# A change to a kernel

A Trainium2 kernel in raw Bass. Each change is traced through the code before it is run; then its result is given, and at the end why.

## The inputs

From the reference program:

~~~python
D_MODEL = 1024
BATCH = 1
SEQ = 256
DEPTH = 1
DA_HEADS = 8
DA_HEAD_DIM = 64
DA_V_DIM = 2 * DA_HEAD_DIM
DA_QK_W = DA_HEADS * 2 * DA_HEAD_DIM
DA_V_W = DA_HEADS * DA_V_DIM
Q_BLOCK = 128
DIL_PAIRS = ((128, 1), (512, 4), (2048, 16))
DIL_HEADS_PER_GROUP = 4
DIL_HEADS = DIL_HEADS_PER_GROUP * len(DIL_PAIRS)
DIL_HEAD_DIM = 64
DIL_W = DIL_HEADS * DIL_HEAD_DIM
DIL_OUT_W = DIL_HEADS_PER_GROUP * DIL_HEAD_DIM
N_BRANCH = 2
IN_COLS = 2 * DA_QK_W + DA_V_W + 3 * DIL_W + N_BRANCH * D_MODEL
ROPE_THETA = 500000.0
ROT_DIM = 16
D_FF = 2816
EPS = 1e-6
NEG = -1e30
N_META = 16
D_HY = 512
HY_GROUPS = 8
HY_SHORT = 3
HY_EMB = 33
HY_BANDS = (HY_EMB - 1) // 2
HY_FFN = 64
HY_TARGET = 1e-2
HY_DECAY_HI = 0.3
HY_DECAY_LO = 1.5
D_RG = 1024
RG_HEADS = 8
RG_HEAD_DIM = D_RG // RG_HEADS
RG_CONV = 4
RG_C = 8.0
PEER_HEADS = 8
N_KEYS = 128
N_EXPERTS = N_KEYS * N_KEYS
D_KEY = 256
D_HALF = D_KEY // 2
PEER_TOPK = 16
PEER_CHUNK = 16
D_IN = 3 * D_HY + 2 * D_RG + 2 * D_MODEL
def setup_inputs(seed=0):
    out = dict(first_inputs(seed))
    for name, value in second_inputs(seed + 1).items():
        if name != "x":
            out[name + "_2"] = value
    return out
def setup_inputs(seed=0):
    import zlib
    import numpy as np
    out = dict(_drawn_inputs(seed))
    spreads = {}
    factors = {'g_final_2': 8.287,
     'g_mix_2': 2.815,
     'b_gate_2': 7.675,
     'hy_conv_b_2': 2.895,
     'hy_b1_2': 2.889,
     'hy_freq_2': 8.0,
     'rg_gate_b_2': 27.47,
     'g_ffn_2': 30.728,
     'rg_conv_b_2': 6.03}
    for name, (base, spread) in spreads.items():
        noise = np.random.default_rng([zlib.crc32(name.encode()), seed]).standard_normal(out[name].shape)
        drawn = base * np.exp(spread * noise) if base else spread * noise
        out[name] = __import__('jax').numpy.asarray(drawn.astype(out[name].dtype))
    for name, factor in factors.items():
        out[name] = (out[name] * factor).astype(out[name].dtype)
    return out
~~~

## The kernel

This version passes the check below. Parts that the changes do not touch are left out, as marked.

~~~python
import math
from contextlib import ExitStack
import numpy as np
# ... lines 4 to 9 stand in the diff
ACT = mybir.ActivationFunctionType
AX = mybir.AxisListType
P = 128
D = 1024
KT = D // P
T = 256
NM = 16
L = T + NM
FF = 2816
FT = FF // P
EPS = 1e-6
DA_H = 8
DH = 64
DIL = ((1, 64), (4, 64), (16, 64))
DIL_H = 4
# ... lines 25 to 33 left out
RG_C = 8.0
PH = 8
# ... lines 36 to 41 stand in the diff
    ("out1", 8), ("ffn2", 3 * FT), ("rgx", 8), ("hyena", 12), ("rggate", 4), ("rgg", 8), ("gl", 16),
    ("hyout", 4), ("rgout", 8), ("out2", 8), ("wq", 16), ("keys", 2), ("experts", 2 * NK),
]
START, N_CHUNKS = {}, 0
for _name, _n in STAGES:
    START[_name] = N_CHUNKS
    N_CHUNKS += _n
# ... lines 49 to 56 left out
COL, N_COLS = {}, 0
# ... lines 58 to 66 left out
PI2 = float(np.float32(np.round((TWO_PI - PI1) * 2 ** 21) / 2 ** 21))
PI3 = float(np.float32(TWO_PI - PI1 - PI2))
# ... lines 69 to 76 stand in the diff
        x = sb("x", [P, KT, L])
        h = sb("h", [P, KT, L])
        sq = sb("sq", [P, KT, L])
# ... lines 80 to 82 left out
        stat = sb("stat", [P, 2, L])
        var, std, rstd = stat[:, 0, :], stat[:, 0, :], stat[:, 1, :]
# ... lines 85 to 90 stand in the diff
                self.base, self.at = base, at
            def take(self, *shape):
                n = int(np.prod(shape))
                piece = self.base[:, self.at:self.at + n]
                self.at += n
                assert self.at <= self.base.shape[1], (self.at, self.base.shape)
                if len(shape) == 2:
                    piece = piece.rearrange("p (a b) -> p a b", a=shape[0])
                if len(shape) == 3:
                    piece = piece.rearrange("p (a b c) -> p a b c", a=shape[0], b=shape[1])
                return piece
# ... lines 102 to 117 stand in the diff
        kfb, ksum, kdif = s.take(2, HY), s.take(3, HY), s.take(3, HY)
        s = Space(arena)
# ... lines 120 to 122 left out
        silu, act = s.take(2, T), s.take(2, T)
        first = s.at
# ... lines 125 to 128 left out
        mask = s.take(3, 2, T)
        da_p, da_a, da_t = s.take(2, 4, T), s.take(2, 2, T), s.take(2, T)
# ... lines 131 to 136 stand in the diff
        rgx = s.take(RT, L)
        xc = [s.take(RT, L), s.take(RT, T)]
# ... lines 139 to 157 left out
        ew = s.take(3, 2, PH * TOPK)
        io16 = s.take(TOPK)
# ... lines 160 to 165 stand in the diff
        dve_step = sem("dve_step")
        act_step = sem("act_step")
        sq_ready, ssq_ready, var_ready, std_ready = sem("sq_ready"), sem("ssq_ready"), sem("var_ready"), sem("std_ready")
        h_ready, x_ready = sem("h_ready"), sem("x_ready")
        flt_pe, flt_arg, flt_sin, flt_k = sem("flt_pe"), sem("flt_arg"), sem("flt_sin"), sem("flt_k")
# ... lines 171 to 176 stand in the diff
        da_turned, da_tcopied, da_out, ot_ready = sem("da_turned"), sem("da_tcopied"), sem("da_out"), sem("ot_ready")
        dl_scores, dl_nbias, dl_exp, dl_prob = sem("dl_scores"), sem("dl_nbias"), sem("dl_exp"), sem("dl_prob")
        dl_turned, dl_tcopied, dl_out, od_ready = sem("dl_turned"), sem("dl_tcopied"), sem("dl_out"), sem("od_ready")
        sub_sq, sub_sum, sub_var, sub_std, oa_ready = sem("sub_sq"), sem("sub_sum"), sem("sub_var"), sem("sub_std"), sem("oa_ready")
        sg_ready, merged_ready = sem("sg_ready"), sem("merged_ready")
        in2_copied, hy_conv, rg_conv, vx_ready = sem("in2_copied"), sem("hy_conv"), sem("rg_conv"), sem("vx_ready")
        vt_turned, vt_ready, spec_ready, ys_ready = sem("vt_turned"), sem("vt_ready"), sem("spec_ready"), sem("ys_ready")
        conv_out, hy_ready = sem("conv_out"), sem("hy_ready")
        rg_gated, rg_tanh, rg_den, rg_sqrt, rg_ready, decay_ready = (
            sem("rg_gated"), sem("rg_tanh"), sem("rg_den"), sem("rg_sqrt"), sem("rg_ready"), sem("decay_ready"))
        merged2_ready = sem("merged2_ready")
        lam_e, sp_ready = sem("lam_e"), sem("sp_ready")
        pq_copied, sc_out, sc_copied = sem("pq_copied"), sem("sc_out"), sem("sc_copied")
        cv_ready, ce_ready, ew_ready, ew_turned, ewt_ready = (
            sem("cv_ready"), sem("ce_ready"), sem("ew_ready"), sem("ew_turned"), sem("ewt_ready"))
# ... lines 192 to 198 stand in the diff
            return buf[:, k, NM:L]
        def ffn_up(base, j):
# ... lines 201 to 206 stand in the diff
            return base + (2 * NK - 1 if e == NK - 1 else 2 * e + 2)
        def tmp_spec(fn, n):
# ... lines 209 to 213 left out
        def gl_tile(pe, tile, m):
            pe.wait_ge(in2_copied, 5 * RT + RT + m - 1)
            tile(START["gl"] + m, ps[:, 4 + m % 2, 0:T], lambda k: real(h, k)).then_inc(chunk_done, 1)
        block = ctx.enter_context(nc.Block())
        @block.sync
        def _(sp):
# ... lines 220 to 243 stand in the diff
            def link(ins):
                steps[0] += 1
                ins.then_inc(act_step, 1)
                act_e.wait_ge(act_step, steps[0])
            A = nc.scalar.activation
            act_e.dma_start(cols[:], cols_d).then_inc(loaded_const, 16)
            act_e.dma_start(square[:], sq_d).then_inc(loaded_const, 16)
            act_e.dma_start(posi.bitcast(I32), pos_d).then_inc(loaded_const, 16)
            act_e.dma_start(x[:, :, 0:NM], meta_d).then_inc(loaded_const, 16)
            act_e.dma_start(zt[0:2 * HB + 1, :], zt_d).then_inc(loaded_const, 16)
            act_e.dma_start(w1[0:2 * HB + 1, :], w1_d).then_inc(loaded_const, 16)
            act_e.dma_start(w2[0:FW, :], w2_d).then_inc(loaded_const, 16)
            act_e.dma_start(w3[0:FW + 1, :], w3_d).then_inc(loaded_const, 16)
# ... lines 257 to 263 stand in the diff
                for k in range(KT):
                    A(sq[:, k, 0:w], src(k), ACT.Square).then_inc(sq_ready, 1)
# ... lines 266 to 274 stand in the diff
            for layer in range(2):
                act_e.wait_ge(flt_arg, layer + 1)
                A(hdn[0:FW, :], arg[0:FW, :], ACT.Sin).then_inc(flt_sin, 1)
            act_e.wait_ge(lam_sum, 1)
            A(small[:, 4:6], ps[:, 7, 0:2], ACT.Exp).then_inc(lam_exp, 1)
            act_e.wait_ge(lam_e, 1)
            A(small[:, 16:32], small[:, 32:48], ACT.Exp, scale=-1.0).then_inc(lam_exp, 1)
            def ffn(f, base):
# ... lines 283 to 297 stand in the diff
            act_e.wait_ge(x_ready, 8)
            squares(2, lambda k: real(x, k), T)
            root(2, T)
            for n in range(28):
# ... lines 302 to 304 left out
                A(raw[:, n % 2, :], ps[:, 4 + n % 2, 0:T], ACT.Copy).then_inc(raw_copied, 1)
            act_e.wait_ge(chunk_done, START["vd"])
            for b in range(4):
                A(va[:, b // 2, (b % 2) * 512:(b % 2 + 1) * 512], ps[:, b, :], ACT.Copy).then_inc(v_copied, 1)
# ... lines 309 to 317 left out
            def gate_copy(n):
                act_e.wait_ge(chunk_done, START["gates"] + n + 1)
                A(sg[:, n, :], ps[:, 4 + n % 2, 0:T], ACT.Copy).then_inc(gate_copied, 1)
            da_exps(0)
            for hd in range(DA_H):
# ... lines 323 to 328 left out
                A(da_at[:, hd % 2, :], ps[:, 6, :], ACT.Copy).then_inc(da_tcopied, 1)
                gate_copy(2 * hd + 1)
            for j in range(DIL_H):
# ... lines 332 to 338 left out
                A(dl_pt[:, :, :, :].rearrange("p a b c -> p a (b c)"), ps[:, 3:6, :], ACT.Copy).then_inc(dl_tcopied, 1)
            act_e.wait_ge(ssq_ready, 3)
            for hd in range(DA_H):
                act_e.wait_ge(ot_ready, hd + 1)
                A(sq[:, hd, 0:T], ot[:, hd, :], ACT.Square).then_inc(sub_sq, 1)
            A(sg[:, :, :], sg[:, :, :], ACT.Sigmoid).then_inc(sg_ready, 1)
# ... lines 345 to 356 stand in the diff
            root(5, T)
            act_e.wait_ge(x_ready, 24)
            act_e.wait_ge(loaded_const, 16 * N_CONST)
            squares(6, lambda k: x[:, k, :], L)
            root(6, L)
            for n in range(RT):
                act_e.wait_ge(chunk_done, START["rgx"] + n + 1)
                A(rgx[:, n, :], ps[:, 4 + n % 2, 0:L], ACT.Copy).then_inc(in2_copied, 1)
            for d in range(2):
                w = L if d == 0 else T
                for g, buf in ((0, r_g), (1, i_g)):
                    for t in range(RT):
                        n = (2 * d + g) * RT + t
                        act_e.wait_ge(rg_gated, n + 1)
                        A(buf[d][:, t, :], ps[:, 4 + n % 2, 0:w], ACT.Sigmoid, bias=col("rg_gate_b_2", n)).then_inc(in2_copied, 1)
            for n in range(3):
                act_e.wait_ge(vt_turned, n + 1)
                A(vt[0:LT[n][1], n, :], ps[0:LT[n][1], n, :], ACT.Copy).then_inc(vt_ready, 1)
            act_e.wait_ge(sp_ready, 2)
            act_e.wait_ge(in2_copied, RT + 4 * RT)
            for d in range(2):
                for t in range(RT):
                    A(m_g[d][:, t, :], r_g[d][:, t, :], ACT.Tanh, scale=small[:, 160 + 8 * d + t:161 + 8 * d + t]).then_inc(rg_tanh, 1)
            act_e.wait_ge(rg_tanh, 2 * RT)
            for d in range(2):
                for t in range(RT):
                    A(r_g[d][:, t, :], r_g[d][:, t, :], ACT.Exp, scale=small[:, 176 + 8 * d + t:177 + 8 * d + t]).then_inc(decay_ready, 1)
            for n in range(RT):
                act_e.wait_ge(chunk_done, START["rgg"] + n + 1)
                A(gg[:, n, :], ps[:, 4 + n % 2, 0:T], ACT.Gelu_apprx_tanh).then_inc(in2_copied, 1)
            for d in range(2):
                act_e.wait_ge(rg_den, d + 1)
                A(m_g[d][:, :, :], m_g[d][:, :, :], ACT.Sqrt).then_inc(rg_sqrt, 1)
            for n in range(16):
                act_e.wait_ge(chunk_done, START["gl"] + n + 1)
                A(sgl[:, n, :], ps[:, 4 + n % 2, 0:T], ACT.Sigmoid, bias=col("b_gate_2", n)).then_inc(in2_copied, 1)
# ... lines 393 to 398 stand in the diff
            for b in range(8):
                act_e.wait_ge(sc_out, b + 1)
# ... lines 401 to 406 stand in the diff
            act_e.wait_ge(ewt_ready, 3)
# ... lines 408 to 422 stand in the diff
            squares(8, lambda k: real(x, k), T)
            root(8, T)
        @block.vector
        def _(dve):
# ... lines 427 to 432 left out
            def mean_square(n, w, width=D, half=False):
                dve.wait_ge(ssq_ready, n + 1)
# ... lines 435 to 438 left out
            def norm_in(n, name, src, dst, w):
                mean_square(n, w)
                for k in range(KT):
                    V.scalar_tensor_tensor(dst(k), src(k), col(name, k), rstd[:, 0:w], ALU.mult, ALU.mult).then_inc(h_ready, 1)
            def norm_out(n, name, half):
                mean_square(n, T, half=half)
                for k in range(KT):
                    link(V.scalar_tensor_tensor(h[:, k, 0:T], acc(k), col(name, k), rstd[:, 0:T], ALU.mult, ALU.mult))
                    V.tensor_tensor(real(x, k), real(x, k), h[:, k, 0:T], ALU.add).then_inc(x_ready, 1)
            def reduce_angle(a, q):
                link(V.tensor_scalar(q, a, 1.0 / TWO_PI, ROUND, ALU.mult, ALU.add))
                link(V.tensor_scalar(q, q, -ROUND, None, ALU.add))
                link(V.scalar_tensor_tensor(a, q, -PI1, a, ALU.mult, ALU.add))
# ... lines 452 to 460 stand in the diff
            link(V.scalar_tensor_tensor(angq, ang, -1.0, ang, ALU.mult, ALU.min))
            link(V.tensor_scalar(angq, angq, math.pi / 2, None, ALU.add))
            V.tensor_scalar(ang, ang, col("rope_sign"), None, ALU.mult).then_inc(rope_arg, 2)
            for layer, b in enumerate(("hy_b1_2", "hy_b2_2")):
                dve.wait_ge(flt_pe, layer + 1)
                at = COL["hy_freq_2"] + layer
                link(V.tensor_scalar(arg[0:FW, :], ps[0:FW, 5, 0:L], cols[0:FW, COL[b]:COL[b] + 1], cols[0:FW, at:at + 1], ALU.add, ALU.mult))
                reduce_angle(arg[0:FW, :], turn[0:FW, :]).then_inc(flt_arg, 1)
            for n, (t0, tn) in enumerate(LT):
# ... lines 470 to 473 left out
                V.tensor_tensor(kdif[0:tn, n, :], kfb[0:tn, 0, :], kfb[0:tn, 1, :], ALU.subtract).then_inc(flt_k, 1)
# ... lines 475 to 497 left out
            link(V.scalar_tensor_tensor(pl, pl, 2.0, w, ALU.mult, ALU.add))
# ... lines 499 to 513 stand in the diff
            dve.wait_ge(rope_sin, 2)
# ... lines 515 to 543 left out
            for hd in range(DA_H):
# ... lines 545 to 547 left out
                if hd:
# ... lines 549 to 554 stand in the diff
                    dve.wait_ge(dl_turned, j)
                for g in range(3):
                    link(V.tensor_tensor(dl_p[:, g, :, :], ps[:, g, :].rearrange("p (q k) -> p q k", q=2), mask[:, g, :, :], ALU.add))
# ... lines 558 to 576 left out
            for n in range(KT):
                dve.wait_ge(chunk_done, START["proj_a"] + n + 1)
                link(V.tensor_tensor(rot[:, 0, :], acc(n), sg[:, 8 + n, :], ALU.mult))
                link(V.tensor_tensor(rot[:, 1, :], ps[:, 4 + n % 2, 0:T], sg[:, n, :], ALU.mult))
                V.tensor_tensor(merged[:, n, :], rot[:, 0, :], rot[:, 1, :], ALU.add).then_inc(merged_ready, 1)
# ... lines 582 to 587 stand in the diff
            for n in range(RT):
                dve.wait_ge(in2_copied, n + 1)
                for d in range(2):
                    w = [col("rg_conv_w_2", (4 * d + j) * RT + n) for j in range(4)]
                    dst = xc[d][:, n, :]
                    src = rgx[:, n, :] if d == 0 else rgx[:, n, NM:L]
                    link(V.tensor_scalar(dst, src, w[0], col("rg_conv_b_2", d * RT + n), ALU.mult, ALU.add))
# ... lines 595 to 602 left out
            for n in range(12):
                dve.wait_ge(chunk_done, START["hyena"] + n + 1)
                src = ps[:, 4 + n % 2, :]
# ... lines 606 to 609 left out
                V.scalar_tensor_tensor(hu[:, n, 0:L - 1], src[:, 1:L], w[2], hu[:, n, 0:L - 1], ALU.mult, ALU.add).then_inc(hy_conv, 1)
# ... lines 611 to 702 left out
            for n, dst in enumerate((e1t, e2t, gt)):
                dve.wait_ge(ew_turned, n + 1)
                V.tensor_copy(dst, ps[:, 4 + n, 0:T]).then_inc(ewt_ready, 1)
# ... lines 706 to 711 left out
            with dve.Fori(1, T // 8) as i:
                for m in range(8):
                    dve.wait_ge(g_token, i * 8 + (m - 7))
                    t = bass.ds(i * 8 + m, 1)
# ... lines 716 to 730 stand in the diff
            dve.wait_ge(x_ready, 40)
            norm_in(8, NORMS[8], lambda k: real(x, k), lambda k: real(h, k), T)
        @block.tensor
        def _(pe):
            M = nc.tensor.matmul
            def land(c):
                pe.wait_ge(landed[c % NS], 16 * (c // NS + 1))
            def tile(c, out, rhs, nk=KT, slot_cols=0):
                land(c)
# ... lines 740 to 745 stand in the diff
                for k in range(KT):
                    pe.wait_ge(sq_ready, KT * n + k + 1)
                    ins = M(ps[:, 6, 0:w], ones, sq[:, k, 0:w], start=(k == 0), stop=(k == KT - 1))
                ins.then_inc(ssq_ready, 1)
            pe.wait_ge(loaded_const, 16 * N_CONST)
            sums(0, T)
            pe.wait_ge(iota_ready, 1)
            M(ps[0:FW, 5, 0:L], w1[0:2 * HB + 1, :], zt[0:2 * HB + 1, :], start=True, stop=True).then_inc(flt_pe, 1)
            pe.wait_ge(flt_sin, 1)
            M(ps[0:FW, 5, 0:L], w2[0:FW, :], hdn[0:FW, :], start=True, stop=True).then_inc(flt_pe, 1)
# ... lines 756 to 763 left out
            for n, (f0, fn) in enumerate(LT):
                if n:
                    pe.wait_ge(flt_k, 6 + 2 * n)
                for d, src in ((0, ksum), (1, kdif)):
                    for m, (t0, tn) in enumerate(LT):
                        ins = M(ps[0:fn, 4 + d, :], dft[0:tn, m, d, f0:f0 + fn], src[0:tn, m, :], start=(m == 0), stop=(m == 2))
                ins.then_inc(flt_pe, 1)
            pe.wait_ge(flt_k, 12)
# ... lines 772 to 803 stand in the diff
            pe.wait_ge(h_ready, 16)
            def swap_tile(n):
# ... lines 806 to 810 left out
                M(ps[:, 6 + n % 2, 0:T], swap, raw[:, n % 2, :], start=True, stop=True).then_inc(swapped, 1)
            for n in range(28):
                if n >= 2:
                    pe.wait_ge(raw_copied, n - 1)
                tile(START["qk"] + n, ps[:, 4 + n % 2, 0:T], lambda k: real(h, k)).then_inc(chunk_done, 1)
# ... lines 816 to 863 left out
            for j in range(DIL_H):
# ... lines 865 to 883 left out
                for n in range(6):
                    g, kt = n // 2, n % 2
                    at = (DIL_H * g + j) * DH
# ... lines 887 to 900 left out
            for n in range(KT):
                if n >= 2:
                    pe.wait_ge(merged_ready, n - 1)
                tile(START["proj_a"] + n, ps[:, 4 + n % 2, 0:T], lambda k: oa[:, k, :]).then_inc(chunk_done, 1)
            pe.wait_ge(merged_ready, KT)
            for n in range(KT):
# ... lines 907 to 913 stand in the diff
            pe.wait_ge(h_ready, 32)
# ... lines 915 to 925 left out
            for d in range(2):
                w = L if d == 0 else T
                for g in range(2):
                    c = START["rggate"] + 2 * d + g
                    land(c)
                    for t in range(RT):
# ... lines 932 to 934 left out
                        M(ps[:, 4 + n % 2, 0:w], ring[:, c % NS, t * P:(t + 1) * P], xc[d][:, t, :], start=True, stop=True).then_inc(rg_gated, 1)
# ... lines 936 to 988 left out
            for n in range(16):
                if n >= 2:
                    pe.wait_ge(pq_copied, n - 1)
                tile(START["wq"] + n, ps[:, 4 + n % 2, 0:T], lambda k: real(h, k)).then_inc(chunk_done, 1)
# ... lines 993 to 1010 left out
            def token(ready, m):
                pe.wait_ge(ab_ready, ready)
                M(ps[:, 4 + m // 4, (m % 4) * P:(m % 4 + 1) * P], sel_b[:, m, :], sel_a[:, m, :], start=True, stop=True).then_inc(g_token, 1)
            for m in range(8):
                token(m + 1, m)
            with pe.Fori(1, T // 8) as i:
                for m in range(8):
                    if m % 4 == 0:
                        pe.wait_ge(g_copied, i * 2 + (m // 4 - 1))
# ... lines 1020 to 1049 stand in the diff
    return w.reshape(k // P, P, n // t, t).transpose(2, 1, 0, 3).reshape(n // t, P, -1)
def _by_row(w):
    return w.reshape(w.shape[0] // P, P, w.shape[1])
def _stream(i):
    def lagged(first, second):
        out = [first[0]]
# ... lines 1056 to 1058 left out
    def mlp(gu, down):
        up = _by_tile(gu)
# ... lines 1061 to 1108 left out
def _constants():
# ... lines 1110 to 1124 left out
    mask = []
    for dil, half in DIL:
# ... lines 1127 to 1132 left out
    sq = np.stack([np.eye(P, dtype=f32), swap, np.ones((P, P), f32)], 1)
# ... lines 1134 to 1157 left out
~~~

## The check

Each version is built for the chip and then run in the instruction-level simulator with its race detector on. The run must end, and the outputs must be finite and agree with the reference within bounds. A version can fail by a data race, a semaphore race, a deadlock, NaN or inf, wrong values, a read of memory that it has not written, or a refusal by the build. The simulator fills memory that was never written with NaN and refuses most reads of bytes that still belong to an earlier tile. The race detector takes semaphore waits and drains, with what follows from them, as order. Queue order serves between TensorE's matmuls and transposes, except in the row-tile case below; on another engine it does not order a compute instruction's write after an earlier compute instruction's read, whatever the distance. It also counts as data races, when nothing orders them, two engines on one PSUM bank and 32-partition quadrant, reads included; two matmuls from different row tiles of one tiling mode into one bank and quadrant; and two Pool instructions in which different Q7 cores both read or both write the same 16 partitions, the cores being counted from each operand's start partition. A wait on an engine's compute instruction covers its earlier compute instructions. Most reads of SBUF or PSUM bytes last written under another tensor's name are refused, padding included.

## Change 1, to the kernel above

~~~diff
--- before.py
+++ after.py
@@ -4,6 +4,7 @@
 import concourse.bass as bass
 from concourse import mybir
 F32 = mybir.dt.float32
+F32R = mybir.dt.float32r
 I32 = mybir.dt.int32
 U32 = mybir.dt.uint32
 ALU = mybir.AluOpType
@@ -36,6 +37,8 @@
 NK = 128
 TOPK = 16
 NS = 6
+NX = 3
+NW = 3
 CW = 1024
 STAGES = [
     ("ffn1", 3 * FT), ("qk", 28), ("va", KT), ("vd", KT), ("gates", 16), ("proj_b", 2), ("proj_a", 8),
@@ -69,8 +72,12 @@
 PI_IN = 3.1415925
 def build(nc, x_d, meta_d, pos_d, stream_d, cols_d, w1_d, w2_d, w3_d, zt_d, decay_d, dft_d, idft_d, mask_d, sq_d, out_d):
     with ExitStack() as ctx:
+        place = {}
         def sb(name, shape, dt=F32):
+            place[name] = -(-nc.sbuf_base // 32) * 32
             return ctx.enter_context(nc.sbuf_tensor(name, shape, dt))
+        def over(name, under, at, shape):
+            return nc.alloc_sbuf_tensor_at(name, shape, dtype=F32R, offset=place[under] + 4 * at)
         def sem(name):
             return ctx.enter_context(nc.semaphore(name))
         ring = sb("ring", [P, NS, CW])
@@ -85,6 +92,11 @@
         small = sb("small", [P, 256])
         arena = sb("arena", [P, NK * T])
         aux = sb("aux", [P, 6240])
+        FFN_AT, FFN_N = 9984, NW * 2 * CW + 2 * KT * T + 4 * T
+        ffn_split = over("ffn_split", "arena", FFN_AT, [P, FFN_N])
+        peer_hi = over("peer_hi", "ring", NX * CW, [P, NW, CW])
+        peer_split = over("peer_split", "aux", 0, [P, NW * CW + 4 * T])
+        peer_h = over("peer_h_hi", "sq", 0, [P, KT, L]), over("peer_h_lo", "h", 0, [P, KT, L])
         ps = ctx.enter_context(nc.psum_tensor("ps", [P, 8, 512], F32))
         class Space:
             def __init__(self, base, at=0):
@@ -102,16 +114,24 @@
         def col(name, n=0):
             at = COL[name] + n
             return cols[:, at:at + 1]
+        def split_pair(s, *shape):
+            return s.take(*shape), s.take(*shape)
         s = Space(aux)
         kre, kim = s.take(3, HY), s.take(3, HY)
         dft = s.take(3, 2, L)
         idft = s.take(3, 2, T)
         s = Space(aux)
         sel_b, sel_a = s.take(8, NK), s.take(8, NK)
+        s.take(2 * CW)
         e1t, e2t, gt = s.take(T), s.take(T), s.take(T)
         iota = s.take(NK)
         ge_p, act_p = s.take(2, T), s.take(2, T)
-        s = Space(arena, 23000)
+        s = Space(peer_split)
+        peer_lo = s.take(NW, CW)
+        peer_w = [(peer_hi[:, n, :], peer_lo[:, (n + 2) % NW, :]) for n in range(NW)]
+        peer_part = split_pair(s, 2, T)
+        s = Space(arena, 23360)
+        assert FFN_AT + FFN_N <= s.at
         zt, w1, w2, w3 = s.take(L), s.take(FW), s.take(FW), s.take(2 * HY)
         arg, turn, hdn = s.take(L), s.take(L), s.take(L)
         decay = s.take(3, 2, HY)
@@ -131,6 +151,9 @@
         da_at, ot = s.take(2, 2 * T), s.take(DA_H, T)
         dl_p, dl_pt = s.take(3, 2, T), s.take(3, 2, T)
         odt = s.take(2, T)
+        s = Space(ffn_split)
+        ffn_w = [split_pair(s, CW) for _ in range(NW)]
+        ffn_h, ffn_act = split_pair(s, KT, T), split_pair(s, 2, T)
         s = Space(arena, first + 4 * T)
         oa, srstd, merged = s.take(DA_H, T), s.take(DA_H, T), s.take(KT, T)
         s = Space(arena)
@@ -160,6 +183,11 @@
         gates_all = arena[:, :].rearrange("p (e t) -> p e t", t=T)
         landed = [sem(f"landed{i}") for i in range(NS)]
         chunk_done = sem("chunk_done")
+        expert_landed = [sem(f"expert_landed{i}") for i in range(NX)]
+        hi_ready = sem("hi_ready")
+        lo_up, lo_down = sem("lo_up"), sem("lo_down")
+        h_hi, h_lo = sem("h_hi"), sem("h_lo")
+        loaded_mask = sem("loaded_mask")
         loaded_const = sem("loaded_const")
         loaded_x = sem("loaded_x")
         iota_ready = sem("iota_ready")
@@ -171,6 +199,7 @@
         lam_prod, lam_sum, lam_exp = sem("lam_prod"), sem("lam_sum"), sem("lam_exp")
         rope_arg, rope_sin = sem("rope_arg"), sem("rope_sin")
         silu_ready, act_ready = sem("silu_ready"), sem("act_ready")
+        act_gated, act_hi = sem("act_gated"), sem("act_hi")
         raw_copied, swapped, qk_ready = sem("raw_copied"), sem("swapped"), sem("qk_ready")
         v_copied, gate_copied = sem("v_copied"), sem("gate_copied")
         da_scores, da_nbias, da_exp, da_mixed = sem("da_scores"), sem("da_nbias"), sem("da_exp"), sem("da_mixed")
@@ -192,7 +221,7 @@
         ab_ready, g_token, g_copied = sem("ab_ready"), sem("g_token"), sem("g_copied")
         gelu_ready, peer_act = sem("gelu_ready"), sem("peer_act")
         stored = sem("stored")
-        N_CONST = 12
+        N_CONST = 11
         def acc(n):
             return ps[:, n // 2, (n % 2) * T:(n % 2 + 1) * T]
         def real(buf, k):
@@ -201,6 +230,7 @@
             return base + (1 if j == 0 else 3 * j)
         def ffn_down(base, j):
             return base + (3 * FT - 1 if j == FT - 1 else 3 * j + 4)
+        HI_EXPERTS, UP_EXPERTS, DOWN_EXPERTS = 2 * 3 * FT, 2 * 2 * FT, 2 * FT
         def expert_u(base, e):
             return base + (0 if e == 0 else 2 * e - 1)
         def expert_v(base, e):
@@ -220,24 +250,69 @@
             sp.dma_start(x[:, :, NM:L], x_d).then_inc(loaded_x, 16)
             for c in range(NS):
                 sp.dma_start(ring[:, c, :], stream_d[c]).then_inc(landed[c], 16)
-            whole = (N_CHUNKS - NS) // NS
+            base = START["experts"]
+            whole = (base - NS) // NS
             with sp.Fori(0, whole) as i:
                 for m in range(NS):
                     sp.wait_ge(chunk_done, i * NS + (m + 1))
                     sp.dma_start(ring[:, m, :], stream_d[bass.ds(i * NS + (NS + m), 1), :, :].rearrange("a p n -> p (a n)")).then_inc(landed[m], 16)
-            for c in range(NS + whole * NS, N_CHUNKS):
+            for c in range(NS + whole * NS, base):
                 sp.wait_ge(chunk_done, c - NS + 1)
                 sp.dma_start(ring[:, c % NS, :], stream_d[c]).then_inc(landed[c % NS], 16)
+            for c in range(NX):
+                sp.wait_ge(chunk_done, max(n for n in range(base) if n % NS == c) + 1)
+                sp.dma_start(ring[:, c, :], stream_d[base + c]).then_inc(expert_landed[c], 16)
+            sp.wait_ge(lo_up, UP_EXPERTS + 1)
+            sp.dma_start(ring[:, 0, :], stream_d[base + NX]).then_inc(expert_landed[0], 16)
+            with sp.Fori(0, (NK - 2) // 3) as i:
+                for m in range(6):
+                    if m % 2 == 0:
+                        sp.wait_ge(lo_up, i * 3 + (UP_EXPERTS + 2 + m // 2))
+                    else:
+                        sp.wait_ge(lo_down, i * 3 + (DOWN_EXPERTS + 1 + m // 2))
+                    slot = (NX + 1 + m) % NX
+                    sp.dma_start(ring[:, slot, :], stream_d[bass.ds(i * 6 + (base + NX + 1 + m), 1), :, :].rearrange("a p n -> p (a n)")).then_inc(expert_landed[slot], 16)
             sp.wait_ge(h_ready, 8 * 6)
             sp.dma_start(out_d, h[:, :, NM:L]).then_inc(stored, 16)
             sp.wait_ge(stored, 16)
         @block.gpsimd
         def _(pool):
+            def lo(r, done, made, slot, split):
+                if made is not None:
+                    pool.wait_ge(lo_up, made)
+                pool.wait_ge(hi_ready, done)
+                nc.gpsimd.tensor_tensor(split[r % NW][1], ring[:, slot, :], split[r % NW][0].bitcast(F32), ALU.subtract).then_inc(lo_up, 1)
+            def ffn(f, base):
+                for r in range(4):
+                    lo(r, f * 3 * FT + r + 1, f * 2 * FT + r if f or r else None, (base + r) % NS, ffn_w)
+                with pool.Fori(0, (FT - 2) // 2) as i:
+                    for m in (2, 3):
+                        for half, r in enumerate((3 * m - 1, 3 * m)):
+                            lo(r, i * 6 + (f * 3 * FT + r + 1), i * 4 + (f * 2 * FT + 2 * m + half), (base + r) % NS, ffn_w)
             nc.gpsimd.memset(hdn[64:65, :], 1.0).then_inc(iota_ready, 1)
+            pool.wait_ge(iota_ready, 1)
+            ffn(0, START["ffn1"])
+            ffn(1, START["ffn2"])
+            pool.wait_ge(lo_up, UP_EXPERTS)
             pool.wait_ge(x_ready, 8 * 4)
             nc.gpsimd.iota(iota, pattern=[[1, NK]], base=0, channel_multiplier=0, allow_small_or_imprecise_dtypes=True).then_inc(iota_ready, 1)
+            pool.wait_ge(iota_ready, 2)
             nc.gpsimd.iota(io16, pattern=[[1, TOPK]], base=0, channel_multiplier=0, allow_small_or_imprecise_dtypes=True).then_inc(iota_ready, 1)
             pool.wait_ge(iota_ready, 3)
+            pool.wait_ge(chunk_done, START["keys"])
+            for k in range(KT):
+                if k:
+                    pool.wait_ge(h_lo, 2 * KT + k)
+                pool.wait_ge(h_hi, 2 * KT + k + 1)
+                nc.gpsimd.tensor_tensor(peer_h[1][:, k, NM:L], real(h, k), peer_h[0][:, k, 0:T].bitcast(F32), ALU.subtract).then_inc(h_lo, 1)
+            pool.wait_ge(h_lo, 3 * KT)
+            lo(0, HI_EXPERTS + 1, None, 0, peer_w)
+            pool.wait_ge(g_copied, T // 4)
+            lo(1, HI_EXPERTS + 2, UP_EXPERTS + 1, 1, peer_w)
+            with pool.Fori(0, (NK - 2) // 6) as i:
+                for m in range(2, 8):
+                    r = expert_u(0, m)
+                    lo(r, i * 12 + (HI_EXPERTS + r + 1), i * 6 + (UP_EXPERTS + m), r % NX, peer_w)
         @block.scalar
         def _(act_e):
             steps = [0]
@@ -257,7 +332,6 @@
             act_e.dma_start(decay, decay_d).then_inc(loaded_const, 16)
             act_e.dma_start(dft, dft_d).then_inc(loaded_const, 16)
             act_e.dma_start(idft, idft_d).then_inc(loaded_const, 16)
-            act_e.dma_start(mask, mask_d).then_inc(loaded_const, 16)
             def squares(n, src, w):
                 if n:
                     act_e.wait_ge(ssq_ready, n)
@@ -266,9 +340,22 @@
             def root(n, w):
                 act_e.wait_ge(var_ready, n + 1)
                 A(std[:, 0:w], var[:, 0:w], ACT.Sqrt).then_inc(std_ready, 1)
+            def ffn_hi(f, base, r, i=None):
+                c = base + r
+                n = 16 * (c // NS + 1)
+                act_e.wait_ge(landed[c % NS], n if i is None else i * 16 + n)
+                if r >= NW:
+                    act_e.wait_ge(chunk_done, c - NW + 1 if i is None else i * 6 + (c - NW + 1))
+                A(ffn_w[r % NW][0], ring[:, c % NS, :], ACT.Copy).then_inc(hi_ready, 1)
+            def input_hi(n, ready, dst):
+                for k in range(KT):
+                    act_e.wait_ge(h_ready, ready + k + 1)
+                    A(dst[:, k, 0:T], real(h, k), ACT.Copy).then_inc(h_hi, 1)
             act_e.wait_ge(loaded_x, 16)
             squares(0, lambda k: real(x, k), T)
             root(0, T)
+            for r in range(NW):
+                ffn_hi(0, START["ffn1"], r)
             act_e.wait_ge(rope_arg, 2)
             A(rope_s, ang, ACT.Sin).then_inc(rope_sin, 1)
             A(rope_c, angq, ACT.Sin).then_inc(rope_sin, 1)
@@ -283,15 +370,24 @@
                 def one(done, buf):
                     act_e.wait_ge(chunk_done, done)
                     A(silu[:, buf, :], ps[:, 4 + buf, 0:T], ACT.Silu).then_inc(silu_ready, 1)
+                ffn_hi(f, base, 3)
+                if f:
+                    act_e.wait_ge(act_ready, FT - 1)
                 one(base + 2, 0)
+                ffn_hi(f, base, 4)
+                ffn_hi(f, base, 5)
                 if f:
                     act_e.wait_ge(act_ready, FT)
                 one(base + 4, 1)
                 with act_e.Fori(0, (FT - 2) // 2) as i:
                     for m in (2, 3):
+                        for r in range(3 * m, 3 * m + 3):
+                            ffn_hi(f, base, r, i)
                         act_e.wait_ge(act_ready, i * 2 + (f * FT + m - 1))
                         one(i * 6 + (base + 3 * m + 1), m % 2)
+            input_hi(0, 0, ffn_h[0])
             ffn(0, START["ffn1"])
+            act_e.dma_start(mask, mask_d).then_inc(loaded_mask, 16)
             act_e.wait_ge(chunk_done, START["qk"])
             squares(1, acc, T)
             root(1, T)
@@ -345,12 +441,16 @@
             act_e.wait_ge(sub_var, 1)
             A(srstd[:, :, :], srstd[:, :, :], ACT.Sqrt).then_inc(sub_std, 1)
             act_e.wait_ge(sub_sum, 1)
+            act_e.wait_ge(merged_ready, KT)
+            for r in range(NW):
+                ffn_hi(1, START["ffn2"], r)
             act_e.wait_ge(chunk_done, START["ffn2"])
             squares(3, acc, T)
             root(3, T)
             act_e.wait_ge(x_ready, 16)
             squares(4, lambda k: real(x, k), T)
             root(4, T)
+            input_hi(1, 2 * KT, ffn_h[0])
             ffn(1, START["ffn2"])
             act_e.wait_ge(chunk_done, START["rgx"])
             squares(5, acc, T)
@@ -393,6 +493,8 @@
             act_e.wait_ge(x_ready, 32)
             squares(7, lambda k: real(x, k), T)
             root(7, T)
+            act_e.wait_ge(ssq_ready, 8)
+            input_hi(2, 4 * KT, peer_h[0])
             for n in range(16):
                 act_e.wait_ge(chunk_done, START["wq"] + n + 1)
                 A(pq[:, n, :], ps[:, 4 + n % 2, 0:T], ACT.Copy).then_inc(pq_copied, 1)
@@ -401,6 +503,15 @@
                 A(sc[:, b // 4, 4 * (b % 4):4 * (b % 4) + 4, :].rearrange("p a b -> p (a b)"), ps[:, b, :], ACT.Copy).then_inc(sc_copied, 1)
             act_e.wait_ge(cv_ready, 2)
             A(ew[:, 2, :, :], ew[:, 2, :, :], ACT.Exp).then_inc(ce_ready, 1)
+            base = START["experts"]
+            def expert_hi(r, i=None):
+                n = 16 * (r // NX + 1)
+                act_e.wait_ge(expert_landed[r % NX], n if i is None else i * 64 + n)
+                n = base + max(0, r - NW + 1)
+                act_e.wait_ge(chunk_done, n if i is None else i * 12 + n)
+                A(peer_w[r % NW][0], ring[:, r % NX, :], ACT.Copy).then_inc(hi_ready, 1)
+            for r in range(NW):
+                expert_hi(r)
             def gate_out(q, done, bank):
                 act_e.wait_ge(g_token, done)
                 A(gates_all[:, :, q], ps[:, bank, :].rearrange("p (t e) -> p e t", t=4), ACT.Copy).then_inc(g_copied, 1)
@@ -408,15 +519,16 @@
             with act_e.Fori(0, T // 8) as i:
                 for m in range(2):
                     gate_out(bass.ds(i * 8 + 4 * m, 4), i * 8 + (4 * m + 4), 4 + m)
-            base = START["experts"]
             def expert(done, buf):
                 act_e.wait_ge(chunk_done, done)
                 A(ge_p[:, buf, :], ps[:, 4 + buf, 0:T], ACT.Gelu_apprx_tanh).then_inc(gelu_ready, 1)
             expert(base + 1, 0)
-            act_e.wait_ge(chunk_done, base + 2)
+            expert_hi(3)
             expert(base + 2, 1)
             with act_e.Fori(0, (NK - 2) // 6) as i:
                 for m in range(2, 8):
+                    expert_hi(2 * m, i)
+                    expert_hi(2 * m + 1, i)
                     act_e.wait_ge(peer_act, i * 6 + (m - 1))
                     expert(i * 12 + (base + 2 * m), m % 2)
             act_e.wait_ge(x_ready, 40)
@@ -452,9 +564,22 @@
                 link(V.scalar_tensor_tensor(a, q, -PI2, a, ALU.mult, ALU.add))
                 link(V.scalar_tensor_tensor(a, q, -PI3, a, ALU.mult, ALU.add))
                 return V.tensor_scalar(a, a, PI_IN, -PI_IN, ALU.min, ALU.max)
+            def split_gated(buf, src, split, n):
+                dve.wait_ge(act_gated, n)
+                V.tensor_copy(split[0][:, buf, :], src[:, buf, :]).then_inc(act_hi, 1)
+                dve.wait_ge(act_hi, n)
+                return V.tensor_tensor(split[1][:, buf, :], src[:, buf, :], split[0][:, buf, :].bitcast(F32), ALU.subtract)
+            def input_lo(n, split):
+                for k in range(KT):
+                    dve.wait_ge(h_hi, n * KT + k + 1)
+                    V.tensor_tensor(split[1][:, k, :], real(h, k), split[0][:, k, :].bitcast(F32), ALU.subtract).then_inc(h_lo, 1)
+            def down_lo(r, done, slot, split):
+                dve.wait_ge(hi_ready, done)
+                V.tensor_tensor(split[r % NW][1], ring[:, slot, :], split[r % NW][0].bitcast(F32), ALU.subtract).then_inc(lo_down, 1)
             dve.wait_ge(loaded_const, 16 * N_CONST)
             dve.wait_ge(loaded_x, 16)
             norm_in(0, NORMS[0], lambda k: real(x, k), lambda k: real(h, k), T)
+            input_lo(0, ffn_h)
             link(V.tensor_copy(ang, posi.bitcast(I32)))
             link(V.tensor_scalar(ang, ang, col("rope_inv"), None, ALU.mult))
             link(reduce_angle(ang, angq))
@@ -499,15 +624,22 @@
             V.tensor_scalar(small[:, 160:176], pl, RG_C, None, ALU.mult).then_inc(sp_ready, 1)
             V.tensor_scalar(small[:, 176:192], pl, -RG_C, None, ALU.mult).then_inc(sp_ready, 1)
             def ffn(f, base):
-                def one(ready, buf):
-                    dve.wait_ge(silu_ready, ready)
-                    V.tensor_tensor(act[:, buf, :], silu[:, buf, :], ps[:, 4 + buf, T:2 * T], ALU.mult).then_inc(act_ready, 1)
+                hi = f * 3 * FT + 1
+                def one(n, buf):
+                    dve.wait_ge(silu_ready, n)
+                    V.tensor_tensor(act[:, buf, :], silu[:, buf, :], ps[:, 4 + buf, T:2 * T], ALU.mult).then_inc(act_gated, 1)
+                    split_gated(buf, act, ffn_act, n).then_inc(act_ready, 1)
                 one(f * FT + 1, 0)
+                down_lo(4, hi + 4, (base + 4) % NS, ffn_w)
                 one(f * FT + 2, 1)
                 with dve.Fori(0, (FT - 2) // 2) as i:
                     for m in (2, 3):
+                        r = 3 * m + 1
+                        down_lo(r, i * 6 + (hi + r), (base + r) % NS, ffn_w)
                         dve.wait_ge(chunk_done, i * 6 + (base + 3 * m - 1))
                         one(i * 2 + (f * FT + m + 1), m % 2)
+                r = 3 * FT - 1
+                down_lo(r, hi + r, (base + r) % NS, ffn_w)
             ffn(0, START["ffn1"])
             norm_out(1, NORMS[1], True)
             norm_in(2, NORMS[2], lambda k: real(x, k), lambda k: real(h, k), T)
@@ -549,6 +681,7 @@
                     da_take(hd - 1)
             da_take(DA_H - 1)
             dve.wait_ge(da_mixed, 2 * DA_H)
+            dve.wait_ge(loaded_mask, 16)
             for j in range(DIL_H):
                 dve.wait_ge(dl_scores, j + 1)
                 if j:
@@ -582,6 +715,7 @@
                 dve.wait_ge(merged_ready, n + 1)
             norm_out(3, NORMS[3], False)
             norm_in(4, NORMS[4], lambda k: real(x, k), lambda k: real(h, k), T)
+            input_lo(1, ffn_h)
             ffn(1, START["ffn2"])
             norm_out(5, NORMS[5], True)
             norm_in(6, NORMS[6], lambda k: x[:, k, :], lambda k: h[:, k, :], L)
@@ -716,15 +850,21 @@
                     rows(m, e1t[:, t], e2t[:, t], gt[:, t])
             base = START["experts"]
             dve.wait_ge(g_copied, T // 4)
-            def expert(e, ready, buf):
-                dve.wait_ge(gelu_ready, ready)
-                V.tensor_tensor(act_p[:, buf, :], ge_p[:, buf, :], e, ALU.mult).then_inc(peer_act, 1)
+            def expert(e, n, buf):
+                dve.wait_ge(gelu_ready, n)
+                V.tensor_tensor(act_p[:, buf, :], ge_p[:, buf, :], e, ALU.mult).then_inc(act_gated, 1)
+                split_gated(buf, act_p, peer_part, n + 2 * FT).then_inc(peer_act, 1)
+            def expert_lo(r, i=None):
+                down_lo(r, HI_EXPERTS + r + 1 if i is None else i * 12 + (HI_EXPERTS + r + 1), r % NX, peer_w)
             expert(gates_all[:, 0, :], 1, 0)
+            expert_lo(2)
             expert(gates_all[:, 1, :], 2, 1)
             with dve.Fori(0, (NK - 2) // 6) as i:
                 for m in range(2, 8):
+                    expert_lo(2 * m, i)
                     dve.wait_ge(chunk_done, i * 12 + (base + 2 * m - 1))
                     expert(gates_all[:, bass.ds(i * 6 + m, 1), :].rearrange("p a t -> p (a t)"), i * 6 + (m + 1), m % 2)
+            expert_lo(2 * NK - 1)
             dve.wait_ge(chunk_done, N_CHUNKS)
             for n in range(KT):
                 V.tensor_tensor(real(x, n), real(x, n), acc(n), ALU.add).then_inc(x_ready, 1)
@@ -740,6 +880,11 @@
                 for k in range(nk):
                     ins = M(out, ring[:, c % NS, slot_cols + k * P:slot_cols + (k + 1) * P], rhs(k), start=(k == 0), stop=(k == nk - 1))
                 return ins
+            def product(out, w, cols_at, act_hl, start, stop):
+                hi, lo = w[0][:, cols_at:cols_at + P], w[1][:, cols_at:cols_at + P]
+                M(out, hi, act_hl[0], start=start, stop=False, skip_group_check=True)
+                M(out, hi, act_hl[1], start=False, stop=False, skip_group_check=True)
+                return M(out, lo, act_hl[0], start=False, stop=stop, skip_group_check=True)
             def sums(n, w):
                 if n:
                     pe.wait_ge(var_ready, n)
@@ -772,32 +917,35 @@
             pe.wait_ge(lam_prod, 2)
             M(ps[:, 7, 0:2], ones, small[:, 0:2], start=True, stop=True).then_inc(lam_sum, 1)
             def ffn(f, base):
-                def first(up, buf, at=0, i=None):
-                    for c, half in ((up - 1, 0), (up, 1)):
-                        n = 16 * (c // NS + 1)
-                        pe.wait_ge(landed[c % NS], n if i is None else i * 16 + n)
+                def first(j, buf, i=None):
+                    r = ffn_up(0, j) - 1
+                    for half in range(2):
+                        n = f * 2 * FT + 2 * j + half + 1
+                        pe.wait_ge(lo_up, n if i is None else i * 4 + n)
                         for k in range(KT):
-                            ins = M(ps[:, 4 + buf, half * T:(half + 1) * T], ring[:, c % NS, k * P:(k + 1) * P], real(h, k), start=(k == 0), stop=(k == KT - 1))
+                            if j == 0 and half == 0:
+                                pe.wait_ge(h_lo, f * KT + k + 1)
+                            ins = product(ps[:, 4 + buf, half * T:(half + 1) * T], ffn_w[(r + half) % NW], k * P, (ffn_h[0][:, k, :], ffn_h[1][:, k, :]), k == 0, k == KT - 1)
                         ins.then_inc(chunk_done, 1)
-                def second(c, buf, begin, end, i=None):
-                    n = 16 * (c // NS + 1)
-                    pe.wait_ge(landed[c % NS], n if i is None else i * 16 + n)
+                def second(j, buf, begin, end, i=None):
+                    r = ffn_down(0, j)
+                    n = f * FT + j + 1
+                    pe.wait_ge(lo_down, n if i is None else i * 2 + n)
                     for t in range(KT):
-                        ins = M(acc(t), ring[:, c % NS, t * P:(t + 1) * P], act[:, buf, :], start=(begin and t % 2 == 0), stop=end, skip_group_check=True)
+                        ins = product(acc(t), ffn_w[r % NW], t * P, (ffn_act[0][:, buf, :], ffn_act[1][:, buf, :]), begin and t % 2 == 0, end)
                     ins.then_inc(chunk_done, 1)
-                first(ffn_up(base, 0), 0)
-                first(ffn_up(base, 1), 1)
+                first(0, 0)
+                first(1, 1)
                 pe.wait_ge(act_ready, f * FT + 1)
-                second(ffn_down(base, 0), 0, True, False)
+                second(0, 0, True, False)
                 with pe.Fori(0, (FT - 2) // 2) as i:
                     for m in (2, 3):
                         pe.wait_ge(act_ready, i * 2 + (f * FT + m - 1))
-                        first(ffn_up(base, m), m % 2, i=i)
+                        first(m, m % 2, i)
                         pe.wait_ge(act_ready, i * 2 + (f * FT + m))
-                        second(ffn_down(base, m - 1), (m - 1) % 2, False, False, i=i)
+                        second(m - 1, (m - 1) % 2, False, False, i)
                 pe.wait_ge(act_ready, f * FT + FT)
-                second(ffn_down(base, FT - 1), (FT - 1) % 2, False, True)
-            pe.wait_ge(h_ready, 8)
+                second(FT - 1, (FT - 1) % 2, False, True)
             ffn(0, START["ffn1"])
             sums(1, T)
             sums(2, T)
@@ -907,7 +1055,6 @@
                 tile(START["out1"] + n, acc(n), lambda k: merged[:, k, :]).then_inc(chunk_done, 1)
             sums(3, T)
             sums(4, T)
-            pe.wait_ge(h_ready, 24)
             ffn(1, START["ffn2"])
             sums(5, T)
             sums(6, L)
@@ -1020,30 +1167,33 @@
                     token(i * 8 + (m + 1), m)
             pe.wait_ge(g_copied, T // 4)
             base = START["experts"]
-            def first(c, buf, i=None):
-                n = 16 * (c // NS + 1)
-                pe.wait_ge(landed[c % NS], n if i is None else i * 32 + n)
+            def first(e, buf, i=None):
+                r = expert_u(0, e)
+                n = UP_EXPERTS + e + 1
+                pe.wait_ge(lo_up, n if i is None else i * 6 + n)
                 for k in range(KT):
-                    ins = M(ps[:, 4 + buf, 0:T], ring[:, c % NS, k * P:(k + 1) * P], real(h, k), start=(k == 0), stop=(k == KT - 1))
+                    ins = product(ps[:, 4 + buf, 0:T], peer_w[r % NW], k * P, (peer_h[0][:, k, 0:T], peer_h[1][:, k, NM:L]), k == 0, k == KT - 1)
                 ins.then_inc(chunk_done, 1)
-            def second(c, buf, begin, end, i=None):
-                n = 16 * (c // NS + 1)
-                pe.wait_ge(landed[c % NS], n if i is None else i * 32 + n)
+            def second(e, buf, begin, end, i=None):
+                r = expert_v(0, e)
+                n = DOWN_EXPERTS + e + 1
+                pe.wait_ge(lo_down, n if i is None else i * 6 + n)
                 for t in range(KT):
-                    ins = M(acc(t), ring[:, c % NS, t * P:(t + 1) * P], act_p[:, buf, :], start=(begin and t % 2 == 0), stop=end, skip_group_check=True)
+                    ins = product(acc(t), peer_w[r % NW], t * P, (peer_part[0][:, buf, :], peer_part[1][:, buf, :]), begin and t % 2 == 0, end)
                 ins.then_inc(chunk_done, 1)
-            first(expert_u(base, 0), 0)
-            first(expert_u(base, 1), 1)
+            pe.wait_ge(h_lo, 3 * KT)
+            first(0, 0)
+            first(1, 1)
             pe.wait_ge(peer_act, 1)
-            second(expert_v(base, 0), 0, True, False)
+            second(0, 0, True, False)
             with pe.Fori(0, (NK - 2) // 6) as i:
                 for m in range(2, 8):
                     pe.wait_ge(gelu_ready, i * 6 + (m - 1))
-                    first(expert_u(base, m), m % 2, i=i)
+                    first(m, m % 2, i)
                     pe.wait_ge(peer_act, i * 6 + m)
-                    second(expert_v(base, m - 1), (m - 1) % 2, False, False, i=i)
+                    second(m - 1, (m - 1) % 2, False, False, i)
             pe.wait_ge(peer_act, NK)
-            second(expert_v(base, NK - 1), (NK - 1) % 2, False, True)
+            second(NK - 1, (NK - 1) % 2, False, True)
             sums(8, T)
 def _by_tile(w, t=P):
     k, n = w.shape
~~~

### Trace

1. Hunks in order.
- F32R, NX=3 and NW=3 are added.
- `over` lays named F32R tensors on others: `ffn_split` on the arena at 9984, `peer_hi` on ring slots 3..5, `peer_split` on aux, `peer_h` on sq and h.
- aux gains a 2*CW gap. Filter scratch in the arena moves from 23000 to 23360. `ffn_w`, `ffn_h` and `ffn_act` are carved out.
- New semaphores: `expert_landed`, `hi_ready`, `lo_up`, `lo_down`, `h_hi`, `h_lo`, `loaded_mask`, `act_gated`, `act_hi`. N_CONST goes from 12 to 11.
- SP: the ring stream stops at "experts"; experts use slots 0..2, gated by `lo_up`/`lo_down`.
- Pool: low parts of up-weights, and the low part of the PEER input.
- ACT: the mask load moves after `ffn(0)`. `ffn_hi`, `input_hi` and `expert_hi` are added.
- DVE: `split_gated`, `input_lo`, `down_lo`, and a `loaded_mask` wait.
- PE: `product` makes three matmuls per old one; waits move to `lo_up`, `lo_down`, `h_lo`; two `h_ready` waits go.

2. Sizes. FFN_N = 3*2*1024 + 2*8*256 + 4*256 = 6144 + 4096 + 1024 = 11264 elements, so `ffn_split` covers 9984..21248, below 23360. Filter scratch from 23360: zt 272, w1 and w2 64 each, w3 1024, arg/turn/hdn 816, decay 3072, kfb 1024, ksum and kdif 3072. That is 9408, ending at 32768 = NK*T exactly, so the assert in `take` holds. peer_split: 3072 + 1024 = 4096. In aux, sel_b and sel_a end at 2048, the gap ends at 4096, and e1t starts at 4096. These fit.

3. N_CONST: the ACT list loses one DMA (mask) from `loaded_const`, and 12 becomes 11. The count agrees.

4. Start of the kernel on SP. x and ring slots 0..5 load, raising `loaded_x` to 16 and each `landed` to 16. Nothing here waits on compute until `chunk_done` 1.

5. Start on ACT. After `loaded_x`, `squares(0)` and `root(0)` run, the latter waiting on `var_ready` 1. Then `ffn_hi(0, START["ffn1"], r)` for r = 0, 1, 2: c = 0, 1, 2, n = 16, `landed` reaches 16, and r < NW so there is no `chunk_done` wait. `hi_ready` becomes 3. These three pass.

6. Start on PE. `sums(0, T)` waits for `loaded_const` 176 and `sq_ready` 1..8, and raises `ssq_ready` to 1. DVE's `mean_square(0)` then proceeds, ACT's root follows, and `norm_in(0)` writes h with eight increments of `h_ready`. No obstacle so far.

7. Next on DVE is the added line `input_lo(0, ffn_h)`. Its first trip is k = 0: `dve.wait_ge(h_hi, n * KT + k + 1)`, so DVE stops at `h_hi` >= 1. Who raises `h_hi`? The only increment printed is in ACT's `input_hi`: `A(dst[:, k, 0:T], real(h, k), ACT.Copy).then_inc(h_hi, 1)`. Pool only waits on `h_hi`, in its PEER part.

8. Where does ACT call `input_hi` first? The call is `input_hi(0, 0, ffn_h[0])`, right before `ffn(0, START["ffn1"])` and after the definition of ffn. Between step 5 and that call ACT executes, in order:
- `act_e.wait_ge(rope_arg, 2)` and two Sin activations,
- for two layers `act_e.wait_ge(flt_arg, layer + 1)` and Sin,
- `act_e.wait_ge(lam_sum, 1)` and Exp,
- `act_e.wait_ge(lam_e, 1)` and Exp.

9. Could `rope_arg` reach 2 before DVE passes `input_lo`? Its increment is `V.tensor_scalar(ang, ang, col("rope_sign"), ...).then_inc(rope_arg, 2)`. On DVE this comes after `link(V.tensor_copy(ang, posi.bitcast(I32)))` and the angle reduction, all of which follow `input_lo(0, ffn_h)` in the code. A wait holds the instructions behind it on its own engine, since each engine has one in-order stream; the Trainium skill describes the VectorE and ScalarE queues as strict FIFO. So `rope_arg` stays 0 while DVE is held.

10. Is there a second source for either semaphore in the omitted lines? ACT's stretch from `ffn_hi` to the call is printed in full: the hunks at 257 and 266 carry it up to the Sin calls, and the printed lines continue through the lam Exps into the ffn hunk. The DVE lines from `norm_in(0)` to the rope increment are printed as well. The helper body of `norm_in` increments `h_ready`, not `h_hi` or `rope_arg`. Pool is printed whole, and neither `h_hi` nor `rope_arg` appears there as an increment. PE increments neither in its printed lines, and `h_hi` is a new name, so unchanged omitted lines cannot raise it.

11. The cycle is therefore: DVE waits for `h_hi` 1 from ACT; ACT waits for `rope_arg` 2 from DVE. Values at the stop: `h_ready` 8, `h_hi` 0, `rope_arg` 0. Pool can run its first `lo` calls: r = 0 needs `hi_ready` 1, r = 1 needs 2 with `lo_up` 1, r = 2 needs 3, r = 3 needs 4, which never comes. PE issues the first filter matmul after `iota_ready` 1, then stops at `flt_sin` 1. SP stops at `chunk_done` 1. No engine breaks the cycle.

12. The second use, for contrast: ACT calls `input_hi(1, 2 * KT, ffn_h[0])` right after `root(4, T)`, and DVE calls `input_lo(1, ffn_h)` right after `norm_in(4)`. `h_ready` reaches 24 and `h_hi` 16 there with nothing of DVE's between, so that placement would run. Only the first one is crossed.

13. Mask load, briefly. It follows ACT's last `one`, which waited for `chunk_done` base + 64, that is 54 + 0 + 9 + 1. Chunks 64 and 65 can then still read `ffn_w[1]`, `ffn_w[2]` and `ffn_act`, while `ffn_h` is finished with. Whether mask lies clear of those depends on lines left out, and the place is later than the stop anyway.

14. Before the stop, is any race possible? ACT writes `ffn_w` hi, Pool reads it behind `hi_ready` and writes the disjoint lo. Constants land at 23360 and above or in aux, off `ffn_split`. DVE's h writes are only read by nobody yet. For operands, ACT's copy into F32R and Pool's subtraction through a same-width bitcast stay in SBUF, so Pool touches no PSUM.

15. Weighing: the cross wait between DVE's `input_lo(0, ffn_h)` and ACT's `wait_ge(rope_arg, 2)` holds on every schedule and is met before the first FFN matmul. The mask question is only possible and comes later. A small chance remains of a builder refusal over the overlaid F32R tensors. The forecast is a deadlock.

Verdict before the run: it deadlocks (chance of passing: 3 in 100).

### Result

The version deadlocked.

~~~text
DeadlockException: Deadlock detected!
simulate(): machine quiescent with 65 timeline(s) still parked — deadlock:
  core 0 I-1378: parked on SemWait { wait: SyncWait { sync_type: semaphore, id: 113, ant_name: Some("h_hi"), wait_mode: sem_ge_imm, wait_value: Some(1), wait_reg: None }, receive_overhead_ns: 7 }
  core 0 I-231: parked on SemWait { wait: SyncWait { sync_type: semaphore, id: 110, ant_name: Some("hi_ready"), wait_mode: sem_ge_imm, wait_value: Some(4), wait_reg: None }, receive_overhead_ns: 35 }
[cut]
~~~

## Trying a fix

Steps 7 to 11 found this: `h_hi` at 1 is DVE's wait in `input_lo(0, ffn_h)`, and `hi_ready` at 4 is Pool's consequent wait. ACT must run `input_hi(0, 0, ffn_h[0])` before its `rope_arg` wait, as step 12's second pair does; moving it keeps DVE's early split.

~~~diff
--- before.py
+++ after.py
@@ -357,4 +357,5 @@
             for r in range(NW):
                 ffn_hi(0, START["ffn1"], r)
+            input_hi(0, 0, ffn_h[0])
             act_e.wait_ge(rope_arg, 2)
             A(rope_s, ang, ACT.Sin).then_inc(rope_sin, 1)
@@ -386,5 +387,4 @@
                         act_e.wait_ge(act_ready, i * 2 + (f * FT + m - 1))
                         one(i * 6 + (base + 3 * m + 1), m % 2)
-            input_hi(0, 0, ffn_h[0])
             ffn(0, START["ffn1"])
             act_e.dma_start(mask, mask_d).then_inc(loaded_mask, 16)
~~~

`norm_in(0)` needs only `root(0, T)` from ACT, so `h_ready` reaches 8, `h_hi` follows to 8, and DVE goes on to `rope_arg`. All counts stay as they were. The high part is now written earlier, at 16128 to 18176 of the arena, which is clear of the filter scratch; the rope buffers are likely clear too. The mask's place and later overlays, hidden until now, are the main remaining risks. A pass is likelier than not. Chance of passing: 77 in 100.

The patched version passed the check.

The run confirms that the cycle is gone and that the later counts and overlays pass this check; the patched version was not run on a chip. The patch cures the fault and gives up no part of the change. Calling `input_lo(0, ffn_h)` on DVE just before `ffn(0, START["ffn1"])` would also break the cycle. In "`norm_in(0)` needs only `root(0, T)` from ACT", "only" is false: `squares(0, ...)` and ACT's constant DMAs are needed too. Where the rope buffers lie stands in lines left out, so that the earlier write of the high part is clear of them rests on this run of the check.

## Why change 1 failed

Instructions behind an unmet wait on one engine do not run; this follows from the code and the result. The Trainium skill calls the ScalarE and VectorE queues strict FIFO, so a chip would hang too (not run). Before the change there was no such handshake: DVE went from `norm_in(0, ...)` straight to the rope angles.

The trace in hindsight. The forecast was right, and by the real cause: steps 7 to 9 decided it, and step 11 closed the cycle, with Pool's stop predicted rightly. Step 14 is false in "Constants land at 23360 and above or in aux". The DMA of `meta_d` goes to `x[:, :, 0:NM]`, and x is a tensor of its own. The outcome does not rest on it. The doubt in step 15 about a builder refusal is settled: the kernel was built and simulated. Step 13 left the mask load open because the placement of mask is left out; the patched version keeps that load in the same place and passes the check, which says nothing about a chip.

To carry over. When a change adds a handshake between two engines, list on each engine the waits that stand before the new increment and the increments that stand behind the new wait; a semaphore in both lists is a deadlock when the value waited for cannot be reached without an increment that stands behind the new wait. In the patched version `h_ready` is in both lists without harm, since its first eight increments come before DVE's new wait. A cycle can also run through a third engine, so a wait on a semaphore that a third engine raises has to be followed through that engine's own waits.
